# A change to a kernel

A Trainium2 kernel in raw Bass. Each change is traced through the code before it is run; then its result is given, and at the end why.

## The inputs

From the reference program:

~~~python
D_MODEL = 1024
BATCH = 1
SEQ = 256
DEPTH = 1
N_HEADS_DIL = 6
N_HEADS_MOBA = 6
N_HEADS_MEM = 4
N_HEADS_MIX = N_HEADS_DIL + N_HEADS_MOBA + N_HEADS_MEM
HEAD_DIM = D_MODEL // N_HEADS_MIX
W_DIL = N_HEADS_DIL * HEAD_DIM
W_MOBA = N_HEADS_MOBA * HEAD_DIM
W_MEM = N_HEADS_MEM * HEAD_DIM
MIX_WIDTH = W_DIL + W_MOBA + W_MEM
IN_WIDTH = 3 * W_DIL + 3 * W_MOBA + W_MEM
DIL_CONFIGS = ((128, 1), (512, 4), (2048, 16))
BAND_BLOCK = 128
MOBA_BLOCK = 256
MOBA_TOPK = 3
MOBA_QBLOCK = 128
MEM_LEN = 256
PEER_HEADS = 8
PEER_NKEYS = 128
PEER_EXPERTS = PEER_NKEYS * PEER_NKEYS
PEER_TOPK = 16
PEER_DKEY = 256
PEER_CHUNK = 128
RMS_EPS = 1e-6
NEG_INF = -1e30
DEPTH_2 = 2
RW_HEADS = 8
RW_HEAD = 64
RW_DIM = RW_HEADS * RW_HEAD
RW_LORA_W = 64
RW_LORA_A = 64
RW_LORA_G = 128
RW_SPLITS = [RW_DIM, 2 * RW_DIM, 3 * RW_DIM, 3 * RW_DIM + RW_LORA_W,
             3 * RW_DIM + RW_LORA_W + RW_LORA_A]
SG_GROUPS = 4
SG_CHUNK = 128
SG_GROUP_DIM = 128
AB_MIX_DIM = RW_DIM + SG_DIM
def setup_inputs(seed=0):
    out = dict(first_inputs(seed))
    for name, value in second_inputs(seed + 1).items():
        if name != "x":
            out[name + "_2"] = value
    return out
def setup_inputs(seed=0):
    import zlib
    import numpy as np
    out = dict(_drawn_inputs(seed))
    spreads = {}
    factors = {'qg_dil': 3.283,
     'kg_dil': 3.652,
     'qg_moba': 3.013,
     'kg_moba': 2.864,
     'qg_mem': 2.923,
     'kg_mem': 2.816,
     'og_dil': 2.992,
     'og_moba': 2.738,
     'og_mem': 3.03,
     'rw_w2_2': 5.317,
     'rw_a0_2': 3.235,
     'rw_k_k_2': 4.996,
     'rw_k_a_2': 4.716,
     'rw_gn_g_2': 8.0,
     'rw_gn_b_2': 8.0,
     'sg_ln_g_2': 8.0,
     'sg_ln_b_2': 8.0,
     'mla_q_norm_2': 8.0,
     'mla_kv_norm_2': 8.0,
     'moe_b_group_2': 4.831,
     'moe_b_expert_2': 8.0}
    for name, (base, spread) in spreads.items():
        noise = np.random.default_rng([zlib.crc32(name.encode()), seed]).standard_normal(out[name].shape)
        drawn = base * np.exp(spread * noise) if base else spread * noise
        out[name] = jnp.asarray(drawn.astype(out[name].dtype))
    for name, factor in factors.items():
        out[name] = (out[name] * factor).astype(out[name].dtype)
    return out
~~~

## The kernel

This version passes the check below. Parts that the changes do not touch are left out, as marked.

~~~python
from collections import deque
from contextlib import ExitStack, contextmanager
import math
import numpy as np
import concourse.bass as bass
from concourse import mybir
ALU = mybir.AluOpType
ACT = mybir.ActivationFunctionType
F32 = mybir.dt.float32
F32R = mybir.dt.float32r
U32 = mybir.dt.uint32
AX = mybir.AxisListType.X
P = 128
S = 256
NT = S // P
D = 1024
DC = D // P
MASKED = -1e32
HD = 64
H_DIL, H_MOBA, H_MEM = 6, 6, 4
H_MIX = H_DIL + H_MOBA + H_MEM
IN_W = 3 * HD * (H_DIL + H_MOBA) + HD * H_MEM
N_ALIBI = H_DIL + H_MOBA
SLOPES = [2.0 ** (-8.0 * (i + 1) / N_ALIBI) for i in range(N_ALIBI)]
PH, PK, TOPK = 8, 128, 16
RW_H, RW_N, CH = 8, 64, 64
NCH = S // CH
HP = RW_H // 2
NG2 = NCH * HP
SG = 4
MLA_H, MLA_NOPE, MLA_ROPE, MLA_V = 16, 64, 32, 64
MLA_QK = MLA_NOPE + MLA_ROPE
XA_H, XA_D = 4, 256
# ... lines 34 to 46 left out
def shape_constants():
    t = np.arange(S)
    dist = (t[:, None] - t[None, :]).astype(np.float32)
    causal = dist >= 0
# ... lines 51 to 57 stand in the diff
    c["window_keys"] = np.concatenate([row + W * np.arange(NE, dtype=np.float32)[None, :],
                                       row + LATE_KEY + W * np.arange(LATE, dtype=np.float32)[None, :]], 1)
# ... lines 60 to 69 stand in the diff
    pack = lambda m: m.reshape(NT, P, half).transpose(1, 0, 2).reshape(P, NT * half)
    c["cos"], c["sin"] = pack(np.cos(ang)), pack(np.sin(ang))
# ... lines 72 to 77 left out
    head = np.arange(HP)[None, :] * 2 + np.arange(P)[:, None] // RW_N
# ... lines 79 to 82 left out
    at, parts, n = {}, [], 0
    for k, v in c.items():
        v = np.ascontiguousarray(v, dtype=np.float32)
        at[k] = (n, v.shape[1])
        n += v.shape[1]
        parts.append(v)
# ... lines 89 to 96 stand in the diff
            ("gn_g", "rw_gn_g_2", P, HP), ("gn_b", "rw_gn_b_2", P, HP), ("sg_b", "sg_b_2", P, SG),
            ("q_norm", "mla_q_norm_2", P, 2), ("kv_norm", "mla_kv_norm_2", P, 2)]
def column_places():
    at, n = {}, 0
    for name, _, _, cols in vector_columns():
        at[name] = (n, cols)
# ... lines 103 to 106 left out
        self.sem = nc.alloc_semaphore(name=name)
        self.count = self.start = 0
    def up(self, n=1):
        self.count += n
        return self.sem
    def at(self, n):
        return self.start + n
    def repeated(self, times, each):
        self.count += (times - 1) * each
class WeightStream:
# ... lines 117 to 122 left out
        self.at, self.turn, self.places = {}, {}, {}
# ... lines 124 to 146 left out
    def load(self, sp):
        n = self.issued
        i, _ = self.next.popleft()
        self.next.append((i, n))
        self.at[n], self.places[n] = i, self.memory(i)
        self.used[i] += 1
        self.turn[n] = self.used[i]
        self.issued += 1
        src = self.sources[n]
        flat = self.slot(n)[:, 0:math.prod(src.shape[1:])]
        dst = (flat.rearrange("p (c n) -> p c n", n=src.shape[2]) if len(src.shape) == 3 else
               flat.rearrange("p (g m n) -> p g m n", g=src.shape[1], m=src.shape[2]))
        sp.dma_start(dst, src).then_inc(self.landed[i].up(16), 16)
    def wait_landed(self, pe, n):
        pe.wait_ge(self.landed[self.at[n]].sem, 16 * self.turn[n])
# ... lines 162 to 166 left out
    def prefetch(self, sp, end, first, freed):
        while self.ready(end):
            old = self.next[0][1]
            if old is not None and old >= first:
                sp.wait_ge(self.k.products.sem, self.k.products.at(freed[old]))
            self.load(sp)
class Kernel:
    def __init__(self, nc, dram, ctx):
        self.nc, self.dram, self.ctx, self.allocated = nc, dram, ctx, 0
        self.signals = []
        def signal(name):
            self.signals.append(Signal(nc, name))
            return self.signals[-1]
        self.products = signal("products")
        self.dve_evacuated = signal("dve_evacuated")
        self.act_evacuated = signal("act_evacuated")
        self.dve_step = signal("dve_step")
        self.act_step = signal("act_step")
        self.small_loaded = signal("small_loaded")
# ... lines 186 to 191 stand in the diff
        self.turned_copied = signal("turned_copied")
        self.heads_ready = signal("heads_ready")
        self.heads_scaled = signal("heads_scaled")
# ... lines 195 to 224 left out
        self.norms_rooted = signal("norms_rooted")
        self.norms_ready = signal("norms_ready")
        self.norms_applied = signal("norms_applied")
# ... lines 228 to 252 left out
        self.ps = ctx.enter_context(nc.psum_tensor("banks", [P, 8, 512], F32))
        self.streams = [WeightStream(self, n) for n in (FIRST_SLOTS, SLOTS)]
        self.stream = self.streams[0]
        self.const_at, _ = shape_constants()
        self.col_at, ncols = column_places()
        self.cols_sb = self.sb("columns", [P, ncols])
        self.ident = self.sb("identity", [P, P])[:, :]
# ... lines 260 to 263 left out
    def sb(self, name, shape, dt=F32, ctx=None):
        self.allocated += 1
        return (ctx or self.ctx).enter_context(self.nc.sbuf_tensor(f"{name}_{self.allocated}", shape, dt))
    @contextmanager
    def stage(self):
        with self.nc.Block() as block:
            yield block
        for s in self.signals:
            s.start = s.count
    def const(self, name, rows=P):
        a, n = self.const_at[name]
        return self.dram["consts"][0:rows, a:a + n]
    def col(self, name, i, rows=P):
        a, _ = self.col_at[name]
        return self.cols_sb[0:rows, a + i:a + i + 1]
    def cols(self, name, rows=P):
        a, n = self.col_at[name]
        return self.cols_sb[0:rows, a:a + n]
    def v(self, ins):
        ins.then_inc(self.dve_step.up(), 1)
        self.nc.vector.wait_ge(self.dve_step.sem, self.dve_step.count)
# ... lines 285 to 287 left out
def load_small(k, pairs, wait=True):
    with k.stage() as block:
        @block.sync
        def _(sp):
            if not k.stream.issued:
                if pairs and k.stream is k.streams[0]:
                    sp.wait_ge(k.small_loaded.sem, k.small_loaded.at(16 * len(pairs)))
                k.stream.prefetch(sp, 0, 0, {})
        @block.scalar
        def _(act):
            for dst, src in pairs:
                act.dma_start(dst, src).then_inc(k.small_loaded.up(16), 16)
            if wait:
                act.wait_ge(k.small_loaded.sem, k.small_loaded.at(16 * len(pairs)))
def run_products(k, units, tiles=(0, 0), beside=None):
# ... lines 303 to 305 left out
    for tile, _, who, copies in units:
# ... lines 307 to 315 left out
        def _(sp):
            k.stream.prefetch(sp, tiles[1], tiles[0], freed)
            if beside:
                beside[2](sp)
# ... lines 320 to 349 left out
def mm(k, out, lhsT, rhs, start=True, stop=True):
    return k.nc.tensor.matmul(out, lhsT, rhs, start=start, stop=stop)
def copy_out(k, out, rows, cols, scale=None, cols0=0, rows0=0):
    def go(eng, ps):
        src = ps[rows0:rows0 + rows, cols0:cols0 + cols]
# ... lines 355 to 362 left out
def token_products(k, xT, kc, tile, cols, c0, width, out, who=None, copy=None):
    units = []
    for tt in range(NT):
        def prod(ps, kk, tt=tt):
# ... lines 367 to 370 left out
        units.append((tile, [lambda ps, kk=kk, prod=prod: prod(ps, kk) for kk in range(kc)],
                      who or "va"[tt % 2], [cp]))
# ... lines 373 to 377 left out
def turn(k, src, n, outT, gain=None, pt=P, tiles=NT):
    units = []
    for c in range(n):
        trs = [lambda ps, c=c, tt=tt: k.nc.tensor.transpose(ps[:, tt * pt:(tt + 1) * pt],
# ... lines 382 to 386 left out
def row_rsqrt(k, jobs, eps):
    nc = k.nc
    with ExitStack() as c:
        sq = k.sb("squares", [P, 2048], ctx=c)
        with k.stage() as block:
# ... lines 392 to 403 left out
            def _(act):
                for n, (_, out) in enumerate(jobs):
                    act.wait_ge(k.dve_step.sem, k.dve_step.at(3 * (n + 1)))
                    nc.scalar.activation(out, out, ACT.Sqrt).then_inc(k.act_step.up(), 1)
def scale_groups(k, jobs):
    with k.stage() as block:
        @block.vector
        def _(dve):
            for rows, f in jobs:
                p, g, w = rows.shape
                k.nc.vector.tensor_tensor(rows, rows, f.unsqueeze(2).to_broadcast([p, g, w]),
                                          ALU.mult).then_inc(k.dve_step.up(), 1)
def layer_norm(k, x, gb, eps=1e-5):
    nc = k.nc
    with ExitStack() as c:
# ... lines 419 to 421 left out
        with k.stage() as block:
            @block.scalar
            def _(act):
                for tt in range(NT):
                    act.wait_ge(k.dve_step.sem, k.dve_step.at(4 * (tt + 1)))
                    nc.scalar.activation(rs[:, tt, :], rs[:, tt, :], ACT.Sqrt).then_inc(k.act_step.up(), 1)
            @block.vector
            def _(dve):
# ... lines 430 to 438 left out
                for tt in range(NT):
                    dve.wait_ge(k.act_step.sem, k.act_step.at(tt + 1))
# ... lines 441 to 542 stand in the diff
            return k.nc.vector.scalar_tensor_tensor(out=x[:, tt, c0:c0 + width], in0=x[:, tt, c0:c0 + width],
                                                    scalar=alpha, in1=ps[:, 0:width], op0=ALU.mult, op1=ALU.add)
        return go
    return at
def project_residual(k, xT, kc, first, x, alpha):
    units = []
    for j in range(2):
        units += token_products(k, xT, kc, first + j, 512, 0, 512, None, "v", residual(k, x, alpha, 512 * j, 512))
    run_products(k, units, (first, first + 2))
def first_block_attention(k, x, tiles):
    nc, sb = k.nc, k.sb
    with ExitStack() as c:
        proj = sb("projections", [P, NT, IN_W], ctx=c)
        kv = sb("memory_kv", [P, NT, 2 * HD * H_MEM], ctx=c)
        with ExitStack() as c2:
# ... lines 558 to 566 left out
            for src, dst, at, gain in ((x, xT, 0, "g_mix"), (mem, memT, NT, "g_memtok")):
                with k.stage() as block:
                    @block.vector
                    def _(dve):
                        for tt in range(NT):
                            nc.vector.tensor_scalar(y[:, tt, :], src[:, tt, :], f[:, at + tt:at + tt + 1], None,
                                                    ALU.mult).then_inc(k.dve_step.up(), 1)
                turn(k, y, DC, dst, lambda ch, gain=gain: k.col(gain, ch))
            units = []
            for j in range(IN_W // 512):
                units += token_products(k, xT, DC, tiles["w_in"] + j, 512, 0, 512,
# ... lines 578 to 589 stand in the diff
            for n, (src, c0, g) in enumerate(((proj, 0, 12), (proj, 3 * wd, 12), (proj, 6 * wd, 4), (kv, 0, 4))):
                g0 = (0, 12, 24, 28)[n]
                jobs.append((src[:, tt, c0:c0 + g * HD].rearrange("p (g w) -> p g w", g=g), gf[:, tt, g0:g0 + g]))
# ... lines 593 to 638 stand in the diff
             lambda a, b, t, i: v.max_index(i[:, 0:8], t[:, 0:8], a),
# ... lines 640 to 642 left out
    for step in steps:
        for item in lists:
            step(*item).then_inc(k.dve_step.up(), 1)
        v.wait_ge(k.dve_step.sem, k.dve_step.count)
def peer_routing(k, hT, tiles, slots_T):
    nc, sb = k.nc, k.sb
    with ExitStack() as c:
# ... lines 650 to 658 left out
        sc = sb("sub_scores", [P, 2, NT, PH, PK], ctx=c)
# ... lines 660 to 678 left out
        rows = sb("slot_rows", [P, NT, 3, PH * TOPK], ctx=c)
# ... lines 680 to 728 left out
        kv = [(sb("xa_k_T", [P, DC, S], ctx=c), sb("xa_v", [P, NT, D], ctx=c)) for _ in range(2)]
        load_small(k, [(memT[:, :, :], k.dram["mem_2_T"])])
        units = []
        for layer, (k_T, v_rows) in enumerate(kv):
# ... lines 733 to 752 left out
def peer_gates(k, slots_T, gates, raw):
    nc = k.nc
    GRP = 4
# ... lines 756 to 763 left out
            def _(sp):
                for key in range(2):
                    for which in range(2):
                        load_key(k, sp, raw, which, key, key)
# ... lines 768 to 809 left out
            def _(pe):
                for b in range(BUF):
                    outer(pe, b, b, False)
                with pe.Fori(1, turns) as i:
                    for b in range(BUF):
                        outer(pe, BUF * i + b, b, True)
                k.products.repeated(turns - 1, BUF)
# ... lines 817 to 830 left out
    src = k.dram[("peer_u_T", "peer_v_rows")[which]][bass.ds(key, 1)].rearrange("a p n -> p (a n)")
# ... lines 832 to 841 left out
            def _(act):
                nc.scalar.activation(hT_high[:, :, :], hT[:, :, :], ACT.Copy).then_inc(k.act_ready.up(), 1)
            @block.vector
            def _(dve):
                dve.wait_ge(k.act_ready.sem, k.act_ready.at(1))
                nc.vector.tensor_tensor(hT_low[:, :, :], hT[:, :, :], hT_high[:, :, :],
                                        ALU.subtract).then_inc(k.dve_step.up(), 1)
# ... lines 849 to 990 left out
    nc, sb = k.nc, k.sb
# ... lines 992 to 1002 left out
                def _(dve):
                    for tt in range(NT):
                        nc.vector.tensor_scalar(y[:, tt, :], x[:, tt, :], f[:, tt:tt + 1], None,
                                                ALU.mult).then_inc(k.dve_step.up(), 1)
# ... lines 1007 to 1022 left out
def store(k, pairs, wait=True):
    with k.stage() as block:
        @block.scalar
        def _(act):
            for dst, src in pairs:
                act.dma_start(dst, src).then_inc(k.rows_stored.up(16), 16)
            if wait:
                act.wait_ge(k.rows_stored.sem, k.rows_stored.at(16 * len(pairs)))
def rwkv_and_gating(k, tiles, hT, cat_T, scratch):
    nc, sb = k.nc, k.sb
# ... lines 1033 to 1045 left out
def rw_shape(k, shapes, name, rows=P):
    a = k.const_at[name][0] - k.const_at[RW_SHAPES[0]][0]
    return shapes[0:rows, a:a + k.const_at[name][1]]
def halves(half):
    return slice(half * 64, (half + 1) * 64)
def rwkv_front(k, tiles, hT, cat_T, scratch, AR, rows, decay_end, bonus_v, gates_T, gained_T, shapes, early, late):
    nc, sb = k.nc, k.sb
    VN, BN, KN = rows
    RATE = math.exp(-0.5)
    t0 = tiles["ab_in"]
    flat = lambda t: t.rearrange("p a b -> p (a b)")
# ... lines 1057 to 1078 left out
        squares = Kt[:, :, :].rearrange("p m (g n) -> p (m g) n", n=P)
        wide = lambda t: t.unsqueeze(2).to_broadcast([P, NT * SG, P])
# ... lines 1081 to 1092 left out
            def _(sp):
                k.stream.prefetch(sp, t0 + 6, t0, freed)
# ... lines 1095 to 1433 left out
    nc, sb = k.nc, k.sb
# ... lines 1435 to 1437 left out
        T, TT, X, Y, tmp = (sb(f"rw_{n}", [P, NG2, CH], ctx=c) for n in (
            "inverse", "inverse_T", "level_product", "Y_rows", "Y_scratch"))
# ... lines 1440 to 1443 left out
        eye = sb("rw_identity", [P, CH], ctx=c)
# ... lines 1445 to 1447 left out
        flat = lambda t: t.rearrange("p a b -> p (a b)")
# ... lines 1449 to 1514 left out
                def turned(ci):
                    pe.wait_ge(k.y_normed.sem, k.y_normed.at(ci + 1))
                    if ci:
                        pe.wait_ge(k.y_taken.sem, k.y_taken.at(ci))
                    heads(7, 0, lambda h, m: Y[h, ci * HP + m, :], lambda h, m: k.ident[h, h], True, True
                          ).then_inc(k.y_turned.up(), 1)
# ... lines 1521 to 1631 left out
def mla(k, x, hT, tiles, load_norm):
    nc, sb = k.nc, k.sb
    with ExitStack() as c:
        q_T = sb("mla_q_T", [MLA_QK, MLA_H, S], ctx=c)
        k_T = sb("mla_k_T", [MLA_QK, MLA_H, S], ctx=c)
        kv = sb("mla_kv", [P, NT, 2048], ctx=c)
        with ExitStack() as c2:
# ... lines 1639 to 1641 left out
            t0 = tiles["mla_in"]
# ... lines 1643 to 1645 left out
            jobs = [(p[:, tt, 256 * i:256 * (i + 1)].unsqueeze(1), f[:, tt, i:i + 1])
# ... lines 1647 to 1664 left out
            with k.stage() as block:
                @block.vector
                def _(dve):
                    v = nc.vector
                    for tt in range(NT):
# ... lines 1670 to 1682 left out
                        v.tensor_copy(kf[:, tt, :, MLA_NOPE:], ks.to_broadcast([P, MLA_H, MLA_ROPE])
                                      ).then_inc(k.dve_step.up(), 1)
                        v.tensor_copy(kf[:, tt, :, 0:MLA_NOPE], kv[:, tt, :].rearrange(
                            "p (h w) -> p h w", h=MLA_H)[:, :, 0:MLA_NOPE]).then_inc(k.dve_step.up(), 1)
            units = []
            for src, dst, who, s in ((q, q_T, "v", MLA_QK ** -0.5), (kf, k_T, "a", None)):
                for h in range(0, MLA_H, 2):
                    def piece(tt, hh, src=src):
                        if src is q:
                            return q[:, tt, hh * MLA_QK:(hh + 1) * MLA_QK]
                        return kf[:, tt, hh, :]
                    trs = [lambda ps, a=a, tt=tt, h=h, piece=piece: nc.tensor.transpose(
                        ps[0:MLA_QK, a * S + tt * P:a * S + (tt + 1) * P], piece(tt, h + a), k.ident)
                        for a in range(2) for tt in range(NT)]
# ... lines 1697 to 1711 stand in the diff
    t0 = tiles[f"xa{layer}"]
    with ExitStack() as c:
# ... lines 1714 to 1720 stand in the diff
            for m in range(4):
                u = feature_products(k, hT, DC, t0 + j, 512, m * P, P, [(q_T[:, 4 * j + m, :], 0, P)], "va"[m % 2])
# ... lines 1723 to 1734 stand in the diff
    first = tiles[f"moe{layer}"]
    with ExitStack() as c:
# ... lines 1737 to 1742 left out
        with ExitStack() as c2:
            NL = NG + NE
            w, bias, iota, ones = router
            lg = sb("router_logits", [P, NT, NL], ctx=c2)
            g8 = sb("group_logits", [P, NT, 8], ctx=c2)
            top = sb("router_top", [P, NT, 8], ctx=c2)
# ... lines 1749 to 1858 left out
                def _(pool):
                    nc.gpsimd.memset(rows_T[:, :, PAIRS:], 0.0).then_inc(k.act_step.up(), 1)
                    pool.wait_ge(k.act_step.sem, k.act_step.at(1))
# ... lines 1862 to 1943 left out
    for ch in range(DC):
# ... lines 1945 to 1949 left out
        last = k.nc.tensor.transpose(ps[:, m * P:(m + 1) * P], hidden_chunk(hid, m), k.ident)
# ... lines 1951 to 1958 left out
    for tt in range(NT):
# ... lines 1960 to 1982 left out
        def _(pool):
            for e in range(NE):
                at = pool.value_load(starts[0:1, e:e + 1], min_val=0, max_val=PAIRS)
                if e >= 2:
                    pool.wait_ge(k.up_products.sem, k.up_products.at(e - 1))
                nc.gpsimd.tensor_copy(b.window[:, e % 2, :, :],
                                      rows_T[:, :, bass.ds(at, W)]).then_inc(k.window_ready.up(), 1)
# ... lines 1990 to 2075 left out
    landed, rows_in, gate, up, silu_in, gated, turned, copied, down, evacuated, parted, shared, combined = (
        nc.alloc_semaphore(name=f"late_{n}_{layer}") for n in
        ("landed", "rows_in", "gate", "up", "silu_in", "gated", "turned", "copied", "down", "evacuated", "parted",
         "shared", "combined"))
# ... lines 2080 to 2159 left out
        def _(dve):
            for tt in range(NT):
                for half in range(2):
                    xs = x[:, tt, half * 512:(half + 1) * 512]
                    k.nc.vector.scalar_tensor_tensor(out=xs, in0=xs, scalar=alpha, in1=k.ps[:, 2 * tt + half, :],
                                                     op0=ALU.mult, op1=ALU.add).then_inc(k.dve_step.up(), 1)
def second_block(k, tiles, out):
    nc, sb = k.nc, k.sb
# ... lines 2168 to 2220 left out
        def columns(w, width=512):
# ... lines 2222 to 2226 left out
        st, tiles = k.stream, {}
        tiles["w_in"] = st.add(columns(wt("w_in")))
        tiles["w_mem_kv"] = st.add(columns(wt("w_mem_kv")))
        tiles["w_out"] = st.add(columns(wt("w_out")))
# ... lines 2231 to 2255 left out
def laid_out(inputs):
# ... lines 2257 to 2261 left out
    a["peer_v_rows"] = np.ascontiguousarray(np.asarray(inputs["peer_v"])[0].reshape(PK, PK, D).transpose(1, 0, 2))
    a["sg_ws_T"] = np.ascontiguousarray(np.asarray(inputs["sg_ws_2"])[0].transpose(2, 0, 1))
# ... lines 2264 to 2270 stand in the diff
    return a
def kernel(**inputs):
# ... lines 2273 to 2285 left out
~~~

## The check

Each version is built for the chip and then run in the instruction-level simulator with its race detector on. The run must end, and the outputs must be finite and agree with the reference within bounds. A version can fail by a data race, a semaphore race, a deadlock, NaN or inf, wrong values, a read of memory that it has not written, or a refusal by the build. The simulator fills memory that was never written with NaN and refuses most reads of bytes that still belong to an earlier tile.

## Change 1, to the kernel above

~~~diff
--- before.py
+++ after.py
@@ -51,7 +51,6 @@
     idist = dist.astype(np.int64)
     count = ((causal & (idist <= 128)).astype(np.float32) + (causal & (idist % 4 == 0))
              + (causal & (idist % 16 == 0))).astype(np.float32)
-    rows = lambda m: m.reshape(NT, P, S).transpose(1, 0, 2).reshape(P, NT * S)
     c = {}
     c["ident"] = np.eye(P, dtype=np.float32)
     row = (np.arange(P) % W).astype(np.float32)[:, None]
@@ -60,10 +59,15 @@
     c["iota"] = np.tile(np.arange(PAIRS + P, dtype=np.float32), (P, 1))
     c["ones"] = np.ones((P, P), np.float32)
     c["before"] = (np.arange(P)[:, None] < np.arange(P)[None, :]).astype(np.float32)
-    c["dist_moba"] = rows(np.where(causal, -dist, MASKED))
-    c["dist_dil"] = rows(np.where(count > 0, -dist, MASKED))
-    c["count"] = rows(count)
-    c["causal"] = rows(np.where(causal, 0.0, MASKED))
+    seen = lambda m: np.concatenate([m[0:P, 0:P], m[P:S, :]], 1)
+    c["dist_moba"] = seen(np.where(causal, -dist, MASKED))
+    c["dist_dil"] = seen(np.where(count > 0, -dist, MASKED))
+    c["log_count"] = seen(np.log(np.maximum(count, 1.0)))
+    group = np.arange(DC) // 3
+    of_group = (group[:, None] == np.arange(3)) / np.array([384.0, 384.0, 256.0])
+    c["group_of"] = np.tile(of_group.reshape(1, DC * 3), (P, 1))
+    c["group_rows"] = np.kron(np.eye(P, 3), np.ones((1, P)))
+    c["causal"] = seen(np.where(causal, 0.0, MASKED))
     half = MLA_ROPE // 2
     inv = 10000.0 ** (-np.arange(half, dtype=np.float32) / half)
     ang = (t[:, None].astype(np.float32) * inv[None, :]).astype(np.float32)
@@ -89,8 +93,8 @@
     return at, np.concatenate(parts, 1)
 def vector_columns():
     return [("g_mix", "g_mix", P, DC), ("g_memtok", "g_memtok", P, DC), ("g_ffn", "g_ffn", P, DC),
-            ("qg_dil", "qg_dil", HD, 1), ("kg_dil", "kg_dil", HD, 1), ("qg_moba", "qg_moba", HD, 1),
-            ("kg_moba", "kg_moba", HD, 1), ("qg_mem", "qg_mem", HD, 1), ("kg_mem", "kg_mem", HD, 1),
+            ("qg_dil", "qg_dil", P, 1), ("kg_dil", "kg_dil", P, 1), ("qg_moba", "qg_moba", P, 1),
+            ("kg_moba", "kg_moba", P, 1), ("qg_mem", "qg_mem", P, 1), ("kg_mem", "kg_mem", P, 1),
             ("og_dil", "og_dil", P, 3), ("og_moba", "og_moba", P, 3), ("og_mem", "og_mem", P, 2),
             ("mu", "ab_mu_2", P, 14), ("w0", "rw_w0_2", P, HP), ("a0", "rw_a0_2", P, HP),
             ("k_k", "rw_k_k_2", P, HP), ("k_a", "rw_k_a_2", P, HP), ("r_k", "rw_r_k_2", P, HP),
@@ -186,6 +190,10 @@
         self.scores_ready = signal("scores_ready")
         self.scores_read = signal("scores_read")
         self.shift_ready = signal("shift_ready")
+        self.diags_ready = signal("diags_ready")
+        self.heads_taken = signal("heads_taken")
+        self.biases_ready = signal("biases_ready")
+        self.group_squares = signal("group_squares")
         self.exps_ready = signal("exps_ready")
         self.probs_ready = signal("probs_ready")
         self.probs_turned = signal("probs_turned")
@@ -441,102 +449,139 @@
                     k.v(nc.vector.reciprocal(rs[:, tt, :], rs[:, tt, :]))
                     k.v(nc.vector.scalar_tensor_tensor(out=x[:, tt, :], in0=x[:, tt, :], scalar=rs[:, tt, :],
                                                        in1=gb[:, 1, :], op0=ALU.mult, op1=ALU.add))
-def attention(k, heads, dv):
+def attention(k, heads, pairs_out, beside=lambda pool, h: None):
     nc, H = k.nc, len(heads)
+    plain = [head[3][0] == "plain" for head in heads]
+    at0 = lambda h, tt: tt * (S if plain[h] else P)
+    width = lambda h, tt: S if plain[h] or tt else P
+    wide = len(heads[0][2](0)) > 1
+    SCORES, TURNS = 4, 4
     with ExitStack() as c:
-        sc = k.sb("scores", [P, 3, NT, S], ctx=c)
-        pT = k.sb("probs_T", [P, 2, 2, S], ctx=c)
+        sc = k.sb("scores", [P, SCORES, 2 * S], ctx=c)
+        pT = k.sb("probs_T", [P, TURNS, 2, S], ctx=c)
+        diag = k.sb("inverse_sums", [P, 2, NT, P], ctx=c)
         top = k.sb("row_max", [P, H, NT], ctx=c)
         den = k.sb("row_sum", [P, H, NT], ctx=c)
+        piece = lambda h, tt: sc[:, h % SCORES, at0(h, tt):at0(h, tt) + width(h, tt)]
+        score = lambda h, tt: k.ps[:, h % SCORES, at0(h, tt):at0(h, tt) + width(h, tt)]
         with k.stage() as block:
             @block.tensor
             def _(pe):
-                for i in range(H + 3):
-                    if i < H:
-                        q, kt, _, _, _ = heads[i]
-                        if i >= 2:
-                            pe.wait_ge(k.scores_read.sem, k.scores_read.at(i - 1))
-                        for tt in range(NT):
-                            for n in range(len(q)):
-                                last = mm(k, k.ps[:, i % 2, tt * S:(tt + 1) * S], q[n][:, tt * P:(tt + 1) * P],
-                                          kt[n], n == 0, n == len(q) - 1)
-                        last.then_inc(k.scores_ready.up(), 1)
-                    h = i - 2
-                    if 0 <= h < H:
-                        pe.wait_ge(k.probs_ready.sem, k.probs_ready.at(h + 1))
-                        if h >= 2:
-                            pe.wait_ge(k.turned_copied.sem, k.turned_copied.at(h - 1))
-                        for kt2 in range(2):
-                            for tt in range(NT):
-                                last = nc.tensor.transpose(k.ps[:, 2 + h % 2, kt2 * S + tt * P:kt2 * S + (tt + 1) * P],
-                                                           sc[:, h % 3, tt, kt2 * P:(kt2 + 1) * P], k.ident)
-                        last.then_inc(k.probs_turned.up(), 1)
-                    h = i - 3
-                    if 0 <= h < H:
-                        pe.wait_ge(k.turned_copied.sem, k.turned_copied.at(h + 1))
-                        if h >= 2:
-                            pe.wait_ge(k.heads_scaled.sem, k.heads_scaled.at(NT * (h - 1)))
-                        for tt in range(NT):
-                            for kt2 in range(2):
-                                last = mm(k, k.ps[:, 4 + h % 2, tt * 256:tt * 256 + dv],
-                                          pT[:, h % 2, kt2, tt * P:(tt + 1) * P], heads[h][2](kt2),
-                                          kt2 == 0, kt2 == 1)
-                        last.then_inc(k.heads_ready.up(), 1)
+                def scores(i):
+                    if i >= SCORES:
+                        pe.wait_ge(k.exps_ready.sem, k.exps_ready.at(NT * (i - SCORES + 2)))
+                    for tt in range(NT):
+                        for n in range(len(heads[i][0])):
+                            for h in (i, i + 1):
+                                q, kt = heads[h][0][n], heads[h][1][n]
+                                last = mm(k, score(h, tt), q[:, tt * P:(tt + 1) * P], kt[:, 0:width(h, tt)],
+                                          n == 0, n == len(heads[i][0]) - 1)
+                                if tt == NT - 1 and n == len(heads[i][0]) - 1:
+                                    last.then_inc(k.scores_ready.up(), 1)
+                def turned(h):
+                    pe.wait_ge(k.diags_ready.sem, k.diags_ready.at(h + 1))
+                    if h >= 2:
+                        pe.wait_ge(k.turned_copied.sem, k.turned_copied.at(h - 1))
+                    for tt in range(NT):
+                        for kt in range(width(h, tt) // P):
+                            last = mm(k, k.ps[:, 4 + h % 2, kt * S + tt * P:kt * S + (tt + 1) * P],
+                                      piece(h, tt)[:, kt * P:(kt + 1) * P], diag[:, h % 2, tt, :])
+                    last.then_inc(k.probs_turned.up(), 1)
+                def values(i):
+                    pe.wait_ge(k.turned_copied.sem, k.turned_copied.at(i + 2))
+                    if wide and i:
+                        pe.wait_ge(k.heads_taken.sem, k.heads_taken.at(i))
+                    elif i >= 4:
+                        pe.wait_ge(k.heads_taken.sem, k.heads_taken.at(i // 2 - 1))
+                    for kt in range(2):
+                        t0 = P if kt and not plain[i] else 0
+                        for h in (i, i + 1):
+                            for m, v in enumerate(heads[h][2](kt)):
+                                rows = slice(0, P) if wide else halves(h % 2)
+                                bank, at = (6 + h % 2, m * S) if wide else (6 + i // 2 % 2, 0)
+                                last = nc.tensor.matmul(k.ps[rows, bank, at + t0:at + S], v, pT[:, h % TURNS, kt, t0:S],
+                                                        start=kt == 0 and m == 0, stop=kt == 1, skip_group_check=True)
+                            if kt and (wide or h == i + 1):
+                                last.then_inc(k.heads_ready.up(), 1)
+                for i in range(H + 4):
+                    if i < H and i % 2 == 0:
+                        scores(i)
+                    if 0 <= i - 2 < H:
+                        turned(i - 2)
+                    if 0 <= i - 4 < H and i % 2 == 0:
+                        values(i - 4)
             @block.vector
             def _(dve):
-                for i in range(H + 3):
+                v = nc.vector
+                def shifted(h):
+                    kind, arg = heads[h][3]
+                    dve.wait_ge(k.scores_ready.sem, k.scores_ready.at(h + 1))
+                    if not plain[h]:
+                        if h >= SCORES:
+                            dve.wait_ge(k.probs_turned.sem, k.probs_turned.at(h - SCORES + 1))
+                        flat = sc[:, h % SCORES, 0:P + S]
+                        ps = k.ps[:, h % SCORES, 0:P + S]
+                        if kind == "alibi":
+                            slope, dist = arg
+                            k.v(v.scalar_tensor_tensor(out=flat, in0=dist, scalar=slope, in1=ps, op0=ALU.mult, op1=ALU.add))
+                        else:
+                            k.v(v.tensor_tensor(flat, arg, ps, ALU.add))
+                    for tt in range(NT):
+                        v.tensor_reduce(top[:, h, tt:tt + 1], (score if plain[h] else piece)(h, tt), AX, ALU.max,
+                                        negate=True).then_inc(k.shift_ready.up(), 1)
+                def inverted(h):
+                    dve.wait_ge(k.exps_ready.sem, k.exps_ready.at(NT * (h + 1)))
+                    v.reciprocal(den[:, h, :], den[:, h, :]).then_inc(k.probs_ready.up(), 1)
+                def copied(h):
+                    dve.wait_ge(k.probs_turned.sem, k.probs_turned.at(h + 1))
+                    if h >= TURNS:
+                        n = h - TURNS
+                        dve.wait_ge(k.heads_ready.sem, k.heads_ready.at(n + 1 if wide else n // 2 + 1))
+                    dst, src = pT[:, h % TURNS, :, :], k.ps[:, 4 + h % 2, :].rearrange("p (a b) -> p a b", a=2)
+                    if not plain[h]:
+                        v.tensor_copy(dst[:, 0, :], src[:, 0, :]).then_inc(k.dve_step.up(), 1)
+                        ins = v.tensor_copy(dst[:, 1, P:S], src[:, 1, P:S])
+                    else:
+                        ins = v.tensor_copy(dst, src)
+                    ins.then_inc(k.turned_copied.up(), 1)
+                for i in range(H + 2):
                     if i < H:
-                        kind, arg = heads[i][3]
-                        flat = sc[:, i % 3, :, :].rearrange("p a b -> p (a b)")
-                        dve.wait_ge(k.scores_ready.sem, k.scores_ready.at(i + 1))
-                        if i >= 3:
-                            dve.wait_ge(k.probs_turned.sem, k.probs_turned.at(i - 2))
-                        if kind == "alibi":
-                            slope, dist, _ = arg
-                            ins = nc.vector.scalar_tensor_tensor(out=flat, in0=dist, scalar=slope,
-                                                                 in1=k.ps[:, i % 2, :], op0=ALU.mult, op1=ALU.add)
-                        elif kind == "masked":
-                            ins = nc.vector.tensor_tensor(flat, arg, k.ps[:, i % 2, :], ALU.add)
-                        else:
-                            ins = nc.vector.tensor_copy(flat, k.ps[:, i % 2, :])
-                        ins.then_inc(k.scores_read.up(), 1)
-                        dve.wait_ge(k.scores_read.sem, k.scores_read.at(i + 1))
-                        k.v(nc.vector.tensor_reduce(top[:, i, :], sc[:, i % 3, :, :], AX, ALU.max))
-                        nc.vector.tensor_scalar(top[:, i, :], top[:, i, :], -1.0, None,
-                                                ALU.mult).then_inc(k.shift_ready.up(), 1)
-                    h = i - 1
-                    if 0 <= h < H:
-                        kind, arg = heads[h][3]
-                        dve.wait_ge(k.exps_ready.sem, k.exps_ready.at(NT * (h + 1)))
-                        if kind == "alibi" and arg[2] is not None:
-                            flat = sc[:, h % 3, :, :].rearrange("p a b -> p (a b)")
-                            k.v(nc.vector.tensor_tensor(flat, flat, arg[2], ALU.mult))
-                            k.v(nc.vector.tensor_reduce(den[:, h, :], sc[:, h % 3, :, :], AX, ALU.add))
-                        nc.vector.reciprocal(den[:, h, :], den[:, h, :]).then_inc(k.probs_ready.up(), 1)
-                    h = i - 3
-                    if 0 <= h < H:
-                        dve.wait_ge(k.probs_ready.sem, k.probs_ready.at(h + 1))
-                        dve.wait_ge(k.heads_ready.sem, k.heads_ready.at(h + 1))
-                        for tt in range(NT):
-                            nc.vector.tensor_scalar(heads[h][4](tt), k.ps[:, 4 + h % 2, tt * 256:tt * 256 + dv],
-                                                    den[:, h, tt:tt + 1], None,
-                                                    ALU.mult).then_inc(k.heads_scaled.up(), 1)
+                        shifted(i)
+                    if 0 <= i - 1 < H:
+                        inverted(i - 1)
+                    if 0 <= i - 2 < H:
+                        copied(i - 2)
+            @block.gpsimd
+            def _(pool):
+                for h in range(H):
+                    pool.wait_ge(k.probs_ready.sem, k.probs_ready.at(h + 1))
+                    if h >= 2:
+                        pool.wait_ge(k.probs_turned.sem, k.probs_turned.at(h - 1))
+                    for tt in range(NT):
+                        ins = nc.gpsimd.tensor_scalar(diag[:, h % 2, tt, :], k.ident, den[:, h, tt:tt + 1], None, ALU.mult)
+                    ins.then_inc(k.diags_ready.up(), 1)
+                    beside(pool, h)
             @block.scalar
             def _(act):
-                for i in range(H + 2):
+                def exps(h):
+                    if plain[h] and h >= SCORES:
+                        act.wait_ge(k.probs_turned.sem, k.probs_turned.at(h - SCORES + 1))
+                    for tt in range(NT):
+                        act.wait_ge(k.shift_ready.sem, k.shift_ready.at(NT * (h + 1) if plain[h] else NT * h + tt + 1))
+                        nc.scalar.activation(piece(h, tt), (score if plain[h] else piece)(h, tt), ACT.Exp,
+                                             bias=top[:, h, tt:tt + 1],
+                                             accum_out=den[:, h, tt:tt + 1]).then_inc(k.exps_ready.up(), 1)
+                def taken(i):
+                    for n in range(2 if wide else 1):
+                        act.wait_ge(k.heads_ready.sem, k.heads_ready.at(i + n + 1 if wide else i // 2 + 1))
+                        src = k.ps[:, 6 + n, :] if wide else k.ps[:, 6 + i // 2 % 2, 0:S]
+                        nc.scalar.activation(pairs_out(i + n if wide else i // 2), src,
+                                             ACT.Copy).then_inc(k.heads_taken.up(), 1)
+                for i in range(H + 5):
                     if i < H:
-                        act.wait_ge(k.shift_ready.sem, k.shift_ready.at(i + 1))
-                        for tt in range(NT):
-                            nc.scalar.activation(sc[:, i % 3, tt, :], sc[:, i % 3, tt, :], ACT.Exp,
-                                                 bias=top[:, i, tt:tt + 1],
-                                                 accum_out=den[:, i, tt:tt + 1]).then_inc(k.exps_ready.up(), 1)
-                    h = i - 2
-                    if h >= 0:
-                        act.wait_ge(k.probs_turned.sem, k.probs_turned.at(h + 1))
-                        if h >= 2:
-                            act.wait_ge(k.heads_ready.sem, k.heads_ready.at(h - 1))
-                        nc.scalar.activation(pT[:, h % 2, :, :].rearrange("p a b -> p (a b)"),
-                                             k.ps[:, 2 + h % 2, :], ACT.Copy).then_inc(k.turned_copied.up(), 1)
+                        exps(i)
+                    if 0 <= i - 5 < H and i % 2:
+                        taken(i - 5)
 def residual(k, x, alpha, c0, width):
     def at(tt):
         def go(eng, ps):
@@ -578,12 +623,17 @@
                                         lambda tt, j=j: proj[:, tt, 512 * j:512 * (j + 1)])
             units += token_products(k, memT, DC, tiles["w_mem_kv"], 512, 0, 512, lambda tt: kv[:, tt, :])
             run_products(k, units, (tiles["w_in"], tiles["w_mem_kv"] + 1))
-        q_T = sb("queries_T", [HD, H_MIX, S], ctx=c)
-        k_T = sb("keys_T", [HD, H_MIX, S], ctx=c)
-        out = sb("mixed_heads", [P, NT, D], ctx=c)
-        masks = sb("attention_constants", [P, 3, NT * S], ctx=c)
+        q_T = sb("queries_T", [P, H_MIX // 2, S], ctx=c)
+        k_T = sb("keys_T", [P, H_MIX // 2, S], ctx=c)
+        mixed = sb("mixed_T", [P, DC, S], ctx=c)
+        squares = sb("mixed_squares_T", [P, DC, S], ctx=c)
+        masks = sb("attention_constants", [P, 3, P + S], ctx=c)
+        biases = sb("dilated_biases", [P, H_DIL, P + S], ctx=c)
+        groups = sb("mixed_groups", [P, 3 * (DC + P)], ctx=c)
         gf = sb("group_factors", [P, NT, 40], ctx=c)
-        load_small(k, [(masks[:, n, :], k.const(name)) for n, name in enumerate(("dist_dil", "dist_moba", "count"))])
+        group_norm = sb("mixed_group_norms", [3, S], ctx=c)
+        load_small(k, [(masks[:, n, :], k.const(name)) for n, name in enumerate(("dist_dil", "dist_moba", "log_count"))]
+                   + [(groups[:, 0:3 * DC], k.const("group_of")), (groups[:, 3 * DC:], k.const("group_rows"))])
         wd = HD * H_DIL
         jobs = []
         for tt in range(NT):
@@ -593,46 +643,77 @@
         row_rsqrt(k, jobs, 1e-6)
         scale_groups(k, jobs)
         units = []
-        at = 0
-        for dst, h0, n, src, c0, gain in ((q_T, 0, 6, proj, 0, "qg_dil"), (k_T, 0, 6, proj, wd, "kg_dil"),
-                                          (q_T, 6, 6, proj, 3 * wd, "qg_moba"), (k_T, 6, 6, proj, 4 * wd, "kg_moba"),
-                                          (q_T, 12, 4, proj, 6 * wd, "qg_mem"), (k_T, 12, 4, kv, 0, "kg_mem")):
-            for h in range(0, n, 2):
-                trs = [lambda ps, a=a, tt=tt, src=src, c0=c0, h=h:
-                       nc.tensor.transpose(ps[0:HD, a * S + tt * P:a * S + (tt + 1) * P],
-                                           src[:, tt, c0 + (h + a) * HD:c0 + (h + a + 1) * HD], k.ident)
-                       for a in range(2) for tt in range(NT)]
-                def gained(eng, ps, dst=dst, h=h0 + h, gain=gain):
-                    o = dst[:, h:h + 2, :].rearrange("p a b -> p (a b)")
+        for dst, p0, n, src, c0, gain in ((q_T, 0, 3, proj, 0, "qg_dil"), (k_T, 0, 3, proj, wd, "kg_dil"),
+                                          (q_T, 3, 3, proj, 3 * wd, "qg_moba"), (k_T, 3, 3, proj, 4 * wd, "kg_moba"),
+                                          (q_T, 6, 2, proj, 6 * wd, "qg_mem"), (k_T, 6, 2, kv, 0, "kg_mem")):
+            for j in range(n):
+                trs = [lambda ps, tt=tt, src=src, c0=c0, j=j:
+                       nc.tensor.transpose(ps[:, tt * P:(tt + 1) * P], src[:, tt, c0 + j * P:c0 + (j + 1) * P], k.ident)
+                       for tt in range(NT)]
+                def gained(eng, ps, dst=dst, p=p0 + j, gain=gain):
                     if eng is nc.scalar:
-                        return eng.activation(o, ps[0:HD, :], ACT.Copy, scale=k.col(gain, 0, HD))
-                    return eng.tensor_scalar(o, ps[0:HD, :], k.col(gain, 0, HD),
-                                             HD ** -0.5 if dst is q_T else 1.0, ALU.mult, ALU.mult)
+                        return eng.activation(dst[:, p, :], ps[:, 0:S], ACT.Copy, scale=k.col(gain, 0))
+                    return eng.tensor_scalar(dst[:, p, :], ps[:, 0:S], k.col(gain, 0), HD ** -0.5, ALU.mult, ALU.mult)
                 units.append((None, trs, "v" if dst is q_T else "a", [gained]))
         run_products(k, units)
+        with k.stage() as block:
+            @block.gpsimd
+            def _(pool):
+                for h in range(H_DIL):
+                    nc.gpsimd.tensor_scalar(biases[:, h, :], masks[:, 0, :], SLOPES[2 * h], None,
+                                            ALU.mult).then_inc(k.biases_ready.up(), 1)
+                    pool.wait_ge(k.biases_ready.sem, k.biases_ready.at(2 * h + 1))
+                    nc.gpsimd.tensor_tensor(biases[:, h, :], biases[:, h, :], masks[:, 2, :],
+                                            ALU.add).then_inc(k.biases_ready.up(), 1)
         heads = []
         for h in range(H_MIX):
             if h < H_DIL:
-                v = lambda kt, h=h: proj[:, kt, 2 * wd + h * HD:2 * wd + (h + 1) * HD]
-                kind = ("alibi", (SLOPES[2 * h], masks[:, 0, :], masks[:, 2, :]))
+                v = lambda kt, h=h: [proj[:, kt, 2 * wd + h * HD:2 * wd + (h + 1) * HD]]
+                kind = ("masked", biases[:, h, :])
             elif h < H_DIL + H_MOBA:
                 g = h - H_DIL
-                v = lambda kt, g=g: proj[:, kt, 5 * wd + g * HD:5 * wd + (g + 1) * HD]
-                kind = ("alibi", (SLOPES[2 * g + 1], masks[:, 1, :], None))
+                v = lambda kt, g=g: [proj[:, kt, 5 * wd + g * HD:5 * wd + (g + 1) * HD]]
+                kind = ("alibi", (SLOPES[2 * g + 1], masks[:, 1, :]))
             else:
                 g = h - H_DIL - H_MOBA
-                v = lambda kt, g=g: kv[:, kt, (H_MEM + g) * HD:(H_MEM + g + 1) * HD]
+                v = lambda kt, g=g: [kv[:, kt, (H_MEM + g) * HD:(H_MEM + g + 1) * HD]]
                 kind = ("plain", None)
-            heads.append(([q_T[:, h, :]], [k_T[:, h, :]], v, kind,
-                          lambda tt, h=h: out[:, tt, h * HD:(h + 1) * HD]))
-        attention(k, heads, HD)
-        jobs = [(out[:, tt, c0:c0 + n].unsqueeze(1), gf[:, tt, i:i + 1])
-                for tt in range(NT) for i, (c0, n) in enumerate(((0, wd), (wd, wd), (2 * wd, D - 2 * wd)))]
-        row_rsqrt(k, jobs, 1e-6)
-        scale_groups(k, jobs)
-        outT = sb("mixed_T", [P, DC, S], ctx=c)
-        turn(k, out, DC, outT, lambda ch: k.col("og_dil", ch))
-        project_residual(k, outT, DC, tiles["w_out"], x, 1.0)
+            heads.append(([q_T[halves(h % 2), h // 2, :]], [k_T[halves(h % 2), h // 2, :]], v, kind))
+        def squared(pool, h):
+            if h >= 7 and h % 2 or h == H_MIX - 1:
+                for p in range((h - 7) // 2, H_MIX // 2 if h == H_MIX - 1 else (h - 5) // 2):
+                    pool.wait_ge(k.heads_taken.sem, k.heads_taken.at(p + 1))
+                    nc.gpsimd.tensor_tensor(squares[:, p, :], mixed[:, p, :], mixed[:, p, :],
+                                            ALU.mult).then_inc(k.group_squares.up(), 1)
+        attention(k, heads, lambda p: mixed[:, p, :], squared)
+        of_group = groups[:, 0:3 * DC].rearrange("p (c g) -> p c g", g=3)
+        rows_of = groups[0:3, 3 * DC:].rearrange("p (g n) -> p g n", g=3)
+        with k.stage() as block:
+            @block.tensor
+            def _(pe):
+                for ch in range(DC):
+                    last = mm(k, k.ps[0:3, 0, 0:S], of_group[:, ch, :], squares[:, ch, :], ch == 0, ch == DC - 1)
+                last.then_inc(k.products.up(), 1)
+                pe.wait_ge(k.norms_ready.sem, k.norms_ready.at(1))
+                for g in range(3):
+                    mm(k, k.ps[:, 1 + g, 0:S], rows_of[:, g, :], group_norm[:, :]).then_inc(k.products.up(), 1)
+            @block.vector
+            def _(dve):
+                v = nc.vector
+                dve.wait_ge(k.products.sem, k.products.at(1))
+                v.tensor_scalar(group_norm[:, :], k.ps[0:3, 0, 0:S], 1e-6, None, ALU.add).then_inc(k.shift_ready.up(), 1)
+                dve.wait_ge(k.norms_rooted.sem, k.norms_rooted.at(1))
+                v.reciprocal(group_norm[:, :], group_norm[:, :]).then_inc(k.norms_ready.up(), 1)
+                for ch in range(DC):
+                    dve.wait_ge(k.products.sem, k.products.at(2 + ch // 3))
+                    v.scalar_tensor_tensor(out=mixed[:, ch, :], in0=mixed[:, ch, :], scalar=k.col("og_dil", ch),
+                                           in1=k.ps[:, 1 + ch // 3, 0:S], op0=ALU.mult,
+                                           op1=ALU.mult).then_inc(k.norms_applied.up(), 1)
+            @block.scalar
+            def _(act):
+                act.wait_ge(k.shift_ready.sem, k.shift_ready.at(1))
+                nc.scalar.activation(group_norm[:, :], group_norm[:, :], ACT.Sqrt).then_inc(k.norms_rooted.up(), 1)
+        project_residual(k, mixed, DC, tiles["w_out"], x, 1.0)
 def top16(k, lists):
     v = k.nc.vector
     steps = [lambda a, b, t, i: v.max(t[:, 0:8], a),
@@ -1697,15 +1778,13 @@
                     units.append((None, trs, who, [copy_out(k, dst[:, h:h + 2, :].rearrange("p a b -> p (a b)"),
                                                             MLA_QK, 512, s)]))
             run_products(k, units)
-        out = sb("mla_out", [P, NT, D], ctx=c)
-        mask = sb("mla_causal", [P, NT * S], ctx=c)
+        outT = sb("mla_out_T", [P, DC, S], ctx=c)
+        mask = sb("mla_causal", [P, P + S], ctx=c)
         load_small(k, [(mask[:, :], k.const("causal"))])
         attention(k, [([q_T[:, h, :]], [k_T[:, h, :]],
-                       lambda kt, h=h: kv[:, kt, h * 128 + MLA_NOPE:(h + 1) * 128], ("masked", mask[:, :]),
-                       lambda tt, h=h: out[:, tt, h * MLA_V:(h + 1) * MLA_V]) for h in range(MLA_H)], MLA_V)
-        outT = sb("mla_out_T", [P, DC, S], ctx=c)
+                       lambda kt, h=h: [kv[:, kt, h * 128 + MLA_NOPE:(h + 1) * 128]], ("masked", mask[:, :]))
+                      for h in range(MLA_H)], lambda p: outT[:, p, :])
         load_norm()
-        turn(k, out, DC, outT)
         project_residual(k, outT, DC, t0 + 4, x, ALPHA)
 def cross_attention(k, x, hT, layer, tiles, load_norm):
     nc, sb = k.nc, k.sb
@@ -1714,7 +1793,6 @@
         q_T = sb("xa_q_T", [P, DC, S], ctx=c)
         k_T = sb("xa_k_T", [P, DC, S], ctx=c)
         v = sb("xa_v", [P, NT, D], ctx=c)
-        out = sb("xa_out", [P, NT, D], ctx=c)
         load_small(k, [(k_T[:, :, :], k.dram["xa_k_T"][layer]), (v[:, :, :], k.dram["xa_v"][layer])], wait=False)
         units = []
         for j in range(2):
@@ -1723,12 +1801,12 @@
                 units.append(u[:3] + ([copy_out(k, q_T[:, 4 * j + m, :], P, S, XA_D ** -0.5)],))
         run_products(k, units, (t0, t0 + 2))
         load_small(k, [])
+        outT = sb("xa_out_T", [P, DC, S], ctx=c)
         attention(k, [([q_T[:, 2 * h, :], q_T[:, 2 * h + 1, :]], [k_T[:, 2 * h, :], k_T[:, 2 * h + 1, :]],
-                       lambda kt, h=h: v[:, kt, h * XA_D:(h + 1) * XA_D], ("plain", None),
-                       lambda tt, h=h: out[:, tt, h * XA_D:(h + 1) * XA_D]) for h in range(XA_H)], XA_D)
-        outT = sb("xa_out_T", [P, DC, S], ctx=c)
+                       lambda kt, h=h: [v[:, kt, h * XA_D + m * P:h * XA_D + (m + 1) * P] for m in range(2)],
+                       ("plain", None)) for h in range(XA_H)],
+                  lambda h: outT[:, 2 * h:2 * h + 2, :].rearrange("p a b -> p (a b)"))
         load_norm()
-        turn(k, out, DC, outT)
         project_residual(k, outT, DC, t0 + 2, x, ALPHA)
 def moe(k, x, hT, layer, tiles, router, load_norm, spare):
     nc, sb = k.nc, k.sb
@@ -2264,7 +2342,7 @@
     a["mem_2_T"] = np.ascontiguousarray(np.asarray(inputs["mem_2"])[0].T.reshape(DC, P, S).transpose(1, 0, 2))
     cols = []
     for name, src, rows, n in vector_columns():
-        m = np.asarray(inputs[src]).reshape(n, rows).T
+        m = np.resize(np.asarray(inputs[src]), (n, rows)).T
         cols.append(np.concatenate([m, np.zeros((P - rows, n), m.dtype)], 0))
     a["columns"] = np.ascontiguousarray(np.concatenate(cols, 1))
     a["consts"] = shape_constants()[1]
~~~

### Trace

1. Hunks in order.
- Constants: `rows` gives way to `seen` (384 columns). `count` becomes `log_count`, and `group_of` and `group_rows` are added.
- `vector_columns`: the six q/k gains grow from 64 to 128 rows.
- Signals: `diags_ready`, `heads_taken`, `biases_ready` and `group_squares` are added.
- `attention`: 4 score slots in banks 0-3, turned probabilities in banks 4-5, values in banks 6-7, and `diag` built on gpsimd.
- `first_block_attention`: packed `q_T`/`k_T`, `biases`, `squares`, and a group norm on banks 0-3.
- `mla` and `cross_attention`: outputs are written already transposed.
- `laid_out`: `np.resize`.

2. Constants. `m[0:P, 0:P]` beside `m[P:S, :]` gives 128 + 256 = 384 columns, which matches `masks [P, 3, P + S]`, `mask [P, P + S]` and `flat = sc[..., 0:P + S]`. The omitted block is queries 0-127 against keys 128-255, which is entirely non-causal. `group` is 0,0,0,1,1,1,2,2, with divisors 384, 384, 256 for chunks of 128. `group_rows` is 128 x 384, and row g is one over columns 128g to 128g+127. `groups` holds 24 + 384 = 408 columns, equal to 3*(8+128). Whether left-out lines use the old `rows` or `count` cannot be seen.

3. Is `log_count` equivalent to the old multiplication? exp(s + log c - max) over its own sum equals c·exp(s) over its sum. Masked entries have log 1 = 0 and a finite bias of at most about -1e32 times a slope, so exp gives 0. The diagonal is always kept, so no sum is zero.

4. Columns. `np.resize(..., (1, 128))` repeats the 64 gains, once for each head half. Other entries keep their sizes, so it acts there as `reshape`. `k.col("og_dil", ch)` runs over 3+3+2 adjacent columns as before.

5. Packed heads. Transpose j covers columns `c0 + j * P`, that is heads 2j and 2j+1. `q_T[halves(h % 2), h // 2, :]` then picks partitions 0-63 or 64-127, and both operands share that start. Could two row tiles write one bank, which the Trainium skill's PSUM page calls a collision? Head i goes to bank i%4 and head i+1 to another. A bank's parity equals the head's parity, so each bank sees one row tile in the score phase. This closes.

6. Score bank reuse. `scores(4)` waits for `exps_ready` at 2*(4-4+2)=4, heads 0 and 1, then writes banks 0 and 1. `scores(8)` waits for 12, heads 0-5; it overwrites heads 4 and 5. `scores(14)` waits for 24, heads 0-11; it overwrites heads 10 and 11. For masked heads the DVE read is completed by `k.v` before the reductions, `shift_ready`, and the exp. Plain heads are read by ACT itself before `exps_ready`.

7. Bank conflict between DVE and ACT on plain heads? The reduction for tt=1 and the exp for tt=0 would read one bank. `NT * (h + 1) if plain[h]` makes ACT wait for both reductions. Masked exps read SBUF, and their tt pieces are disjoint.

8. SBUF score slot. For head 4, DVE waits for `probs_turned` at 1 before overwriting slot 0. Plain head 12 is written by ACT, which waits for `probs_turned` at 9, head 8. The plain layout is 0:256 and 256:512; the masked one is 0:128 and 128:384. Both `score` and `piece` use `at0`, so producer and consumer agree.

9. Diagonal. Pool waits for `probs_ready` h+1, and from h=2 for `probs_turned` h-1, freeing slot h%2. Both pool instructions touch SBUF only, as GPSIMD requires. Only the second increments. Could PE see the first unfinished? Each Q7 core finishes its share of one instruction before the next, and completion joins all eight, so the second's completion covers the first. The product sum over q' of exp[q',k]·diag[q',q] gives exp[q,k]/sum[q], the normalised transpose.

10. Turned banks. For a masked head, tt=0 writes kt=0 only, and tt=1 writes both. Columns 256:384 stay unwritten. The copy takes `src[:, 0, :]` and `src[:, 1, P:S]`, and `values` reads kt=1 from `t0 = P`. No unwritten byte is read. Bank 4+h%2 is rewritten only after `turned_copied` h-1. The first of the two DVE copies increments only `dve_step`; VectorE is a strict FIFO with one streaming pipe, and the second copy ends after it.

11. Value accumulation, narrow. Heads i and i+1 share a bank at partitions 0-63 and 64-127, each starting at kt=0. Would the second start clear the first's bits? The Trainium skill's PSUM page limits the clear to the written 32-partition quadrants; 0,1 and 2,3 are disjoint. With masked kt=1, columns 128:256 add and 0:128 keep kt=0's result. Both use K=128, so these are column tiles rather than different row tiles.

12. Value accumulation, wide. m=0 starts and clears the full bank; m=1, kt=0 finds its bits clear and overwrites columns 256:512; kt=1 adds to both. The order m0, m1 puts the clear before any data of m1.

13. Value bank reuse. Narrow i=4 waits for `heads_taken` 1 and reuses bank 6; i=14 waits for 6, pair 5, which used bank 7. Wide i=2 waits for 2. `heads_ready` rises once a pair or once a wide head, matching ACT's targets. `pT` slot h%4 is rewritten by head 4 after `heads_ready` 1, and by head 15 after 11//2+1=6.

14. Can the engines lock? PE: i=4 runs scores(4), turned(2), values(0). The last needs copies 0 and 1, which DVE issues at its i=2 and 3. scores(6) needs exps 0-3, and these come before `taken(0)`, which ACT issues at i=5. `taken(0)` follows exps(5), whose scores come earlier on PE than values(0). In the middle, taken(6) follows exps(11), whose scores(10) comes before values(6). DVE copied(4), after shifted(6), needs turned(4), issued after scores(6). At the end values(14) is PE i=18 and taken(14) ACT i=19, both within range. XA has values(0), values(2) at 4 and 6 and takes at 5 and 7. Every wait points to earlier work.

15. Pool `squared`: h=7,9,11,13 give p=0,1,2,3 and h=15 gives 4..7. At h=7 it waits for pair 0; that needs neither diagonal 7 nor a later one. The final wait for 8 comes after diagonal 15. All eight chunks are squared.

16. Biases. Counts run 1..12 and `at(2 * h + 1)` follows the multiply of head h. Only Pool increments, so the in-place read is ordered. This also covers the warning about Pool reads after Pool writes.

17. Group norm. `products` reaches 1 after eight matmuls; DVE adds eps, ACT roots, DVE inverts, and PE broadcasts to banks 1-3 at counts 2, 3, 4. DVE waits `2 + ch // 3`, ending at 4. Each operation has at most one PSUM tensor input. `shift_ready.at(1)` uses the start refreshed by `stage()`.

18. Outputs. MLA pair p fills features 128p..128p+127; XA head h fills chunks 2h and 2h+1. `outT` is written in full before projection.

19. Space. The attention temporaries grow by about 8 KiB, and the first block's attention peak by about 10 KiB; MLA's peak grows less, because `out` is dropped. The fixed slots and outer tiles are left out, so no total can be formed.

20. Weighing. No fault follows from the printed lines. The riskiest access is the shared value bank with two starts, closed by `rows = slice(0, P) if wide else halves(h % 2)` and the quadrant-wide clear; the next is the plain read by two engines, closed by `NT * (h + 1)`. What remains is an unseen SBUF total and the builder's acceptance of `negate=True`. The forecast is a pass.

Verdict before the run: it passes the check (chance of passing: 82 in 100).

### Result

The version passed the check.

## Why change 1 passed

A near version failed with a data race:

~~~text
PsumBankConflict: PSUM bank conflict (core 0): Activation READ(banks) and the earlier DVE READ(banks) both use PSUM bank 0, partitions 0-31, and nothing orders them: the earlier instruction is DVE instruction #143 and engine Activation is only synchronized with DVE instructions through #142.
Prior Instruction I-1000 : DVE TensorReduce out=[dt.float32@row_max_26_set+25:[[32, 128], [1, 1]]] in=[dt.float32@banks_set+256:[[4096, 128], [1, 256]]] op=AluOpType.max axis=AxisListType.X negate=True  update:S[shift_ready]++1
[cut]
~~~

From that version to this one:

~~~diff
--- before.py
+++ after.py
@@ -568,5 +568,5 @@
                         act.wait_ge(k.probs_turned.sem, k.probs_turned.at(h - SCORES + 1))
                     for tt in range(NT):
-                        act.wait_ge(k.shift_ready.sem, k.shift_ready.at(NT * h + tt + 1))
+                        act.wait_ge(k.shift_ready.sem, k.shift_ready.at(NT * (h + 1) if plain[h] else NT * h + tt + 1))
                         nc.scalar.activation(piece(h, tt), (score if plain[h] else piece)(h, tt), ACT.Exp,
                                              bias=top[:, h, tt:tt + 1],
~~~

The place that could most easily break is a plain head's score bank, which two engines read directly. DVE issues two reductions on `score(h, tt)`, and ACT then runs two exps on the same `score(h, tt)`. For a plain head `at0` is 0 and 256, so both halves lie in bank `h % SCORES`. The deciding rule is the PSUM skill page's: ScalarE and VectorE reading one bank and quadrant together collide, even on disjoint columns, and the message reports the same rule.

The line that holds is `act.wait_ge(..., k.shift_ready.at(NT * (h + 1) if plain[h] else NT * h + tt + 1))`. Both reductions are complete before the first exp.

In the near version, `NT * h + tt + 1` released ACT after the first reduction only. Its message names `row_max` element 25, which is 2*12 + 1: head 12, tt=1. The read starts at `banks` offset 256 in bank 12 % 4 = 0. ACT was ordered with DVE only through #142, while the second reduction is #143.

Masked heads may keep the smaller target. DVE adds the bias and writes their scores to SBUF through `k.v` first, so the reductions and exps both read `piece`, not PSUM.

The trace in hindsight. The forecast was right. Step 7 decided it: it asked about exactly this bank conflict and closed it with `NT * (h + 1) if plain[h]`. One reason in step 19 is false: MLA's growth is not smaller because `out` is dropped, since `outT` takes the same 8192 bytes during attention. The growth there is 8192 bytes of temporaries less 512 bytes for the narrower mask, or 7680 bytes. The recount agrees: the score waits are 4, 12 and 24, the space growth is 8192 bytes in `attention` and 10336 bytes at the first block's attention peak. Step 20 ranked the shared value bank above the plain read; the near run failed at the plain read. Step 2 rested on left-out lines for other uses of `rows` and `count`, and step 19 for the SBUF total. The pass settles both, and the builder's acceptance of `negate=True`, for the build and simulator; a chip run is not run.

To carry over. When softmax scores stay in PSUM and one engine takes the row maximum while another takes the exp, check that the second engine waits for every read of that bank by the first, not only for the tile it consumes.
